# A change to a kernel

A Trainium2 kernel in raw Bass. Each change is traced through the code before it is run; then its result is given, and at the end why.

## The inputs

From the reference program:

~~~python
D_MODEL = 1024
BATCH = 1
SEQ = 512
DEPTH = 2
CTX_LEN = 256
GRID_W = 64
W_BRANCH = 512
N_BRANCH = 3
N_HEADS = 8
N_KV_HEADS = 2
GROUP = N_HEADS // N_KV_HEADS
HEAD_DIM = 64
ROPE_FREQS = HEAD_DIM // 4
ROPE_BASE = 10000.0
Q_BLOCK = 128
ATTN_SCALE = HEAD_DIM ** -0.5
HYENA_ORDER = 2
FILTER_EMB = 33
FILTER_BANDS = (FILTER_EMB - 1) // 2
FILTER_HIDDEN = 64
HYENA_TARGET = 1e-2
FAST_DECAY_PCT = 0.3
SLOW_DECAY_PCT = 1.5
MIN_DECAY = math.log(HYENA_TARGET) / SLOW_DECAY_PCT
MAX_DECAY = math.log(HYENA_TARGET) / FAST_DECAY_PCT
EPS = 1e-6
A_COLS = 4 * W_BRANCH
H_COLS = 4 * W_BRANCH
Q_COLS = N_HEADS * HEAD_DIM
KV_COLS = N_KV_HEADS * HEAD_DIM
H_OFF = A_COLS
C_OFF = H_OFF + H_COLS
K_OFF = C_OFF + Q_COLS
V_OFF = K_OFF + KV_COLS
Z_OFF = V_OFF + KV_COLS
G_OFF = Z_OFF + W_BRANCH
IN_COLS = G_OFF + N_BRANCH * D_MODEL
kernel_name = 'hybrid_conv_hyena_gqa_dit_block'
_drawn_inputs = setup_inputs
def setup_inputs(seed: int = 0) -> dict:
    key = jax.random.key(seed)
    ks = jax.random.split(key, 22)
    f32 = jnp.float32
    nrm = lambda k, shape, s: jax.random.normal(k, shape, f32) * s
    return {
        'x': nrm(ks[0], (BATCH, SEQ, D_MODEL), 1.0),
        'c': nrm(ks[1], (BATCH, D_MODEL), 1.0),
        'ctx': nrm(ks[2], (BATCH, CTX_LEN, D_MODEL), 1.0),
        'c_ctx': nrm(ks[3], (D_MODEL,), 1.0),
        'norm_g': 1.0 + nrm(ks[4], (DEPTH, D_MODEL), 0.02),
        'w_mod': nrm(ks[5], (DEPTH, D_MODEL, 3 * D_MODEL), 0.5 * D_MODEL ** -0.5),
        'b_mod': nrm(ks[6], (DEPTH, 3 * D_MODEL), 0.02),
        'w_in': nrm(ks[7], (DEPTH, D_MODEL, IN_COLS), D_MODEL ** -0.5),
        'conv_a': nrm(ks[8], (DEPTH, 3, W_BRANCH), 3 ** -0.5),
        'conv_h': nrm(ks[9], (DEPTH, 3, 3 * W_BRANCH), 3 ** -0.5),
        'filt_w1': nrm(ks[10], (DEPTH, FILTER_EMB, FILTER_HIDDEN), FILTER_EMB ** -0.5),
        'filt_b1': nrm(ks[11], (DEPTH, FILTER_HIDDEN), 0.02),
        'filt_w2': nrm(ks[12], (DEPTH, FILTER_HIDDEN, FILTER_HIDDEN), FILTER_HIDDEN ** -0.5),
        'filt_b2': nrm(ks[13], (DEPTH, FILTER_HIDDEN), 0.02),
        'filt_w3': nrm(ks[14], (DEPTH, FILTER_HIDDEN, HYENA_ORDER * 2 * W_BRANCH), FILTER_HIDDEN ** -0.5),
        'filt_b3': nrm(ks[15], (DEPTH, HYENA_ORDER * 2 * W_BRANCH), 0.02),
        'filt_freq': 1.0 + nrm(ks[16], (DEPTH, 2, FILTER_HIDDEN), 0.1),
        'hyena_bias': nrm(ks[17], (DEPTH, HYENA_ORDER, W_BRANCH), 0.5),
        'q_norm_g': 1.0 + nrm(ks[18], (DEPTH, HEAD_DIM), 0.02),
        'k_norm_g': 1.0 + nrm(ks[19], (DEPTH, HEAD_DIM), 0.02),
        'w_branch': nrm(ks[20], (DEPTH, N_BRANCH, W_BRANCH, D_MODEL), W_BRANCH ** -0.5),
        'w_out': nrm(ks[21], (DEPTH, D_MODEL, D_MODEL), D_MODEL ** -0.5),
    }
def setup_inputs(seed=0):
    import zlib
    import numpy as np
    out = dict(_drawn_inputs(seed))
    spreads = {}
    factors = {'ctx': 8.0,
     'c_ctx': 3.853,
     'norm_g': 7.014,
     'b_mod': 3.115,
     'filt_w1': 3.404,
     'filt_b1': 8.0,
     'filt_w2': 3.196,
     'filt_b2': 8.0,
     'filt_w3': 3.877,
     'filt_b3': 59.463,
     'filt_freq': 8.0,
     'q_norm_g': 64.0,
     'k_norm_g': 64.0}
    for name, (base, spread) in spreads.items():
        noise = np.random.default_rng([zlib.crc32(name.encode()), seed]).standard_normal(out[name].shape)
        drawn = base * np.exp(spread * noise) if base else spread * noise
        out[name] = __import__('jax').numpy.asarray(drawn.astype(out[name].dtype))
    for name, factor in factors.items():
        out[name] = (out[name] * factor).astype(out[name].dtype)
    return out
~~~

## The kernel

This version passes the check below. Parts that the changes do not touch are left out, as marked.

~~~python
import concourse.bass as bass
from concourse import mybir
from contextlib import ExitStack, contextmanager
D = 1024
KD = D // 128
SEQ, CTX = 512, 256
DEPTH = 2
WB = 512
CB = WB // 128
NH, NKV, HD = 8, 2, 64
FEMB, FHID = 33, 64
EPS = 1e-6
# ... lines 13 to 21 left out
LOOP = 18
MODS = 6
LMODS = 5
# ... lines 25 to 31 stand in the diff
NV = 94
C1, C2 = 6.28125, 0.0019350051879882812
C3 = 6.283185307179586 - C1 - C2
MAGIC = 12582912.0
PI_IN = 3.1415925
def build(nc, d_stream, d_mod, d_cc, d_x, d_ctx, d_vec, d_fw1, d_fw2, d_w3, d_feats, d_dec, d_tab, d_rope,
# ... lines 38 to 42 left out
    def at(name, shape, kb, dt=f32):
        return nc.alloc_sbuf_tensor_at(name, shape, dt, offset=BASE + int(kb * K))
# ... lines 45 to 71 left out
    ya = at("ya", [128, CB, SEQ], 85)
    ya_lo = at("ya_lo", [128, CB, SEQ], 85, f32r)
    vb = at("vb", [128, CB, SEQ], 93)
    zs = at("zs", [128, CB, SEQ], 101)
# ... lines 76 to 80 left out
    feats = at("feats", [FEMB, SEQ], 85)
    arg = at("arg", [FHID, SEQ], 87)
    turn = at("turn", [FHID, SEQ], 89)
    h1 = at("h1", [FHID, SEQ], 91)
    fw1 = at("fw1", [FEMB, FHID], 93)
    fw2 = at("fw2", [FHID, FHID], 93.5)
# ... lines 87 to 101 left out
    h2 = at("h2", [FHID + 1, SEQ], 169)
# ... lines 103 to 146 left out
    sg = at("sg", [128, 2, SEQ], 157)
    tg = at("tg", [128, 2, SEQ], 161)
    ctx = ExitStack()
    with ctx:
# ... lines 151 to 159 left out
        s_dve = sem("s_dve")
# ... lines 161 to 172 left out
        class Job:
            def __init__(self, name, layer, who, full, first_unit):
                self.name, self.layer, self.who, self.full, self.u0 = name, layer, who, full, first_unit
                self.L = SEQ if who == 0 else CTX
# ... lines 177 to 180 left out
                self.nk = SEQ + CTX if who == 0 else CTX
                self.k0 = 0 if who == 0 else SEQ
                self.kt = self.nk // 128
                L, T, FT, full = self.L, self.T, self.FT, self.full
                steps, nt = NH * T, 6 if full else 2
                self.total = dict(xin=16 * (layer == 0 or who == 1), sq=8, msq=7, msd=nt - 1, ms=1, nmsd=1, nms=1, rt=1, rs=1, nrt=1, nrs=1, rbc=1, xt=8,  hh=8, hl=8,
                                  qraw=nt, rsx=1, qsq=nt - 1, qn=nt - 1, qbc=nt - 1)
# ... lines 188 to 194 stand in the diff
                        qk=steps, mx=steps, ex=steps, rd=steps, tp=steps, ph=steps, pl=steps,
                        rt2=steps // 2, rb=steps // 2, pv=steps // 2, oout=steps // 2, yc=1, bh=CB + 2, bl=CB + 2, et=KD, em=KD,
                        sg=2 + 2 * KD, pm=2 + 2 * KD, mg=KD, gh=KD, gl=KD, xo=KD)
                self.prefix = "" if full else f"{name}_"
# ... lines 199 to 205 left out
            def s(self, name):
                assert name in self.total, name
                return sems[self.prefix + name]
            def at(self, name, value):
                return self.s(name), value + self.base[name]
        u = 0
        jobs = []
        for name, layer, who, full in (("c0", 0, 1, True), ("x0", 0, 0, True), ("c1", 1, 1, False), ("x1", 1, 0, True)):
            jobs.append(Job(name, layer, who, full, u))
            u += U_LAYER if full else 4
        N_UNITS = u
        c0, x0, c1, x1_ = jobs
# ... lines 218 to 223 stand in the diff
        h_of = lambda j: (hc_hi, hc_lo) if j is c1 else (h_hi, h_lo)
        def gated_unit(j, r, f):
# ... lines 226 to 229 left out
        def first_units(j, s):
            steps = NH * j.T
            weight = [(q + 1) % 2 * (q < steps - 2) if j.who == 0 else int(q < steps - 1) for q in range(steps)]
# ... lines 233 to 260 left out
        def _(sp):
# ... lines 262 to 286 left out
            for j in jobs:
                if j.full:
                    segment(d_stream[j.layer], 0, j.u0, U_LAYER)
                else:
                    segment(d_stream[j.layer], U_QKV, j.u0, 4)
# ... lines 292 to 294 left out
        def _(pool):
# ... lines 296 to 302 left out
            nc.gpsimd.memset(heads2[0:HD, 0:1], 1.0).then_inc(s_const, 1)
            pool.wait_ge(s_const, 5)
# ... lines 305 to 310 stand in the diff
                    pool.wait_ge(*prev.at("bl", CB + 2))
                if j is not x1_:
# ... lines 313 to 323 stand in the diff
                    pool.wait_ge(*prev.at("gl", KD))
                else:
                    pool.wait_ge(s_mused, KD)
                pool.dma_start(dec[:, 0:T, :], d_dec[j.who]).then_inc(j.s("dec"), 16)
                pool.dma_start(w3s[:, :, :], d_w3[ly, 0]).then_inc(j.s("w3"), 16)
# ... lines 329 to 334 stand in the diff
                L, T, ly = j.L, j.T, j.layer
                G = nc.gpsimd
                for r in range(4):
# ... lines 338 to 340 left out
                    if r == 1:
                        pool.wait_ge(*j.at("kgen", 2 * T))
                        pool.dma_start(w3s[:, :, :], d_w3[ly, 1]).then_inc(j.s("w3"), 16)
                if j.who == 0:
# ... lines 345 to 347 left out
                if j is x1_:
                    pool.wait_ge(*x0.at("stored", 16 * KD))
                pool.dma_start(xr[:, :, 0:L], source(j)).then_inc(j.s("xr"), 16)
                for nx in after[j]:
                    start(nx)
                for nx in after[j]:
                    if nx.full:
# ... lines 355 to 363 left out
        def _(act):
            chain = Chain(act, s_act)
            def split_hi(n, i=0, per=0):
# ... lines 367 to 372 left out
                nc.scalar.activation(w_hi[:, n % RING, :], raw[:, n % RAW, :], ACT.Copy).then_inc(s_hi, 1)
            def used(n, i=0, per=0):
                act.wait_ge(s_used, n + 1 + i * per)
            def square(j, k):
                if j is x1_:
                    act.wait_ge(*x0.at("xo", k + 1))
                else:
                    act.wait_ge(*j.at("xin", 16))
                slots = (2, 4)[j.who]
                if k >= slots:
# ... lines 383 to 393 stand in the diff
            def modulate(j, k):
                if k == 0 and before[j] is not None:
                    act.wait_ge(*before[j].at("mg", KD))
                act.wait_ge(*j.at("xt", k + 1))
                nc.scalar.activation(h_of(j)[0][:, k, 0:j.L], xt[:, j.who, k % 2, 0:j.L], ACT.Identity,
                                     bias=modv[:, j.layer, k, j.who:j.who + 1]).then_inc(j.s("hh"), 1)
            def out_of_psum(j, ti, u, raw_rows, squares):
                L = j.L
                for half in range(2):
                    split_hi(u + 2 * ti + half)
                used(u + 2 * ti + 1)
                if ti == 1:
                    nc.scalar.activation(vx[:, j.k0:j.k0 + L], ps[:, 1, 0:L], ACT.Copy).then_inc(j.s("qraw"), 1)
                else:
                    m = 0 if ti == 0 else ti - 1
                    nc.scalar.activation(raw_rows[:, m, 0:L], ps[:, ti, 0:L], ACT.Copy).then_inc(j.s("qraw"), 1)
                    act.wait_ge(*j.at("qraw", ti + 1))
                    nc.scalar.activation(squares[:, m, 0:L], raw_rows[:, m, 0:L], ACT.Square).then_inc(j.s("qsq"), 1)
            def head_roots(j, n, spread_rows):
                act.wait_ge(*j.at("ms", 1))
                nc.scalar.activation(rs[:, 0:n], ms[:, 0:n], ACT.Sqrt).then_inc(j.s("rt"), 1)
                act.wait_ge(*j.at("rs", 1))
                nc.scalar.activation(spread_rows[:, 0:n, :], rs[:, 0:n].rearrange("p (a o) -> p a o", o=1)
# ... lines 417 to 424 stand in the diff
            act.wait_ge(s_mused, KD)
            nc.scalar.activation(mrow[:, :, :], ps[0:2, 0:6, :], ACT.Copy).then_inc(s_mrow, 1)
            for n in range(LEAD):
                split_hi(n - LEAD)
            for j in full_jobs:
                L, T, Lh, FT, ly, who = j.L, j.T, j.Lh, j.FT, j.layer, j.who
                for k in range(KD):
                    if j is x1_ and k == KD // 2:
                        for ti in range(2):
                            out_of_psum(c1, ti, c1.u0, qraw_c, qsq_c)
                    if j is not x0:
                        modulate(j, k)
                act.sem_inc(j.s("eva"), 9)
                if before[j] is not None:
                    act.wait_ge(*before[j].at("stored", 16 * KD))
                tw = j.TW // CB
                with act.Fori(0, 2, 1) as i:
                    for ti in range(9):
                        sub = ti // 4
                        for half in range(2):
# ... lines 445 to 447 left out
                        if ti == 8:
                            nc.scalar.activation(zs[:, bass.ds(i + 2, 1), 0:L].rearrange("p o l -> p (o l)"), bank, ACT.Silu)\
                              .then_inc(j.s("eva"), 1)
                        elif ti % 4 == 3:
                            nc.scalar.activation(szh[:, 0:L], bank, ACT.Silu).then_inc(j.s("eva"), 1)
                        else:
                            act.wait_ge(*j.at("cv", 6 * i + (3 * sub + 1)))
                            nc.scalar.activation(pads[:, 1 + ti % 4, 1:L + 1], bank, ACT.Copy).then_inc(j.s("eva"), 1)
                        if ti in (2, 6):
                            act.wait_ge(*j.at("tab", 16))
                            nc.scalar.activation(tab_hi[:, bass.ds(i * (2 * tw) + sub * tw, tw)], traw[:, bass.ds(i * (2 * tw) + sub * tw, tw)],
                                                 ACT.Copy).then_inc(j.s("tabh"), 1)
# ... lines 460 to 464 left out
                def gated(r, f):
                    n = gated_unit(j, r, f)
                    if f == 4:
                        used(n + 1)
                        nc.scalar.activation(zs[:, r, 0:L], ps[:, 6, 0:L], ACT.Silu).then_inc(j.s("ze"), 1)
                    if f == 0:
                        used(n + 1)
                        if r:
                            act.wait_ge(*j.at("ya", r))
                        nc.scalar.activation(pa[:, 0:L], ps[:, 6, 0:L], ACT.Copy).then_inc(j.s("fva"), 1)
                    if f == 3:
                        used(n + 1)
                        act.wait_ge(*j.at("fvd", 2 * r + 2))
                        nc.scalar.activation(pa[:, 0:L], ps[:, 7, 0:L], ACT.Silu).then_inc(j.s("fva"), 1)
# ... lines 479 to 482 left out
                def last_modulation(n):
                    if j is not c0 or LMOD_STEPS[n] is None:
                        return
                    kind, q = LMOD_STEPS[n]
                    if kind == P:
                        for m in (q + 3, q + 4):
                            if LMODS <= m < 3 * KD:
                                modulation_load(m)
                    else:
                        act.wait_ge(s_lmused, KD * (q + 1))
                        nc.scalar.activation(lmrow[:, :, :], ps[0:2, 2:4, :], ACT.Copy).then_inc(s_lmrow, 1)
# ... lines 494 to 498 left out
                for r in range(4):
                    for tt in range(T):
                        act.wait_ge(*j.at("kt", r * T + tt + 1))
                        nc.scalar.activation(kp_hi[:, tt, :], kt[:, tt % 2, :], ACT.Copy).then_inc(j.s("kh"), 1)
# ... lines 503 to 510 left out
                    for ft in range(FT):
# ... lines 512 to 514 left out
                        nc.scalar.activation(e_sb[:, :], ps[:, 2 * ft, :], ACT.Copy).then_inc(j.s("ke"), 1)
# ... lines 516 to 520 left out
                    for ft in range(FT):
# ... lines 522 to 525 left out
                        nc.scalar.activation(e_sb[:, :], ps[:, 2 * ft, :], ACT.Copy).then_inc(j.s("ue"), 1)
# ... lines 527 to 535 left out
                        nc.scalar.activation(y_hi[:, :, :, :].rearrange("p a b c -> p (a b c)"),
                                             p1[:, :, :, :].rearrange("p a b c -> p (a b c)"), ACT.Copy).then_inc(j.s("yh"), 1)
# ... lines 538 to 548 left out
                for ti in range(6):
                    out_of_psum(j, ti, uq, qraw, qsq)
                    if ti < CB:
                        act.wait_ge(*j.at("ya", ti + 1))
                        nc.scalar.activation(ya_hi[ti][:, 0:L], ya[:, ti, 0:L], ACT.Copy).then_inc(j.s("bh"), 1)
# ... lines 554 to 567 left out
                act.wait_ge(*(j.at("qr", 1) if who == 0 else j.at("qn", 1)))
# ... lines 569 to 573 left out
                def queries(m):
                    act.wait_ge(*(j.at("qr", m + 1) if who == 0 else j.at("qn", m + 1)))
                    for e in range(2):
                        rows = slice(64 * e, 64 * e + 64)
                        nc.scalar.activation(q_hl[rows, 2 * (m - 1) + e, 0:L], qn[m][rows, 0:L], ACT.Copy).then_inc(j.s("ksp"), 1)
# ... lines 579 to 582 left out
                nc.scalar.activation(v_hi[:, 0:j.kt, :].rearrange("p a c -> p (a c)"),
                                     ps[:, 0:2, :].rearrange("p a c -> p (a c)")[:, 0:j.nk], ACT.Copy).then_inc(j.s("vh"), 1)
# ... lines 585 to 592 left out
                def hi_of_p(s):
# ... lines 594 to 597 left out
                    nc.scalar.activation(pt_hi[:, grp % 2, 0:j.kt, 128 * q:128 * q + 128],
                                         ps[:, 4:6, :].rearrange("p a c -> p (a c)")[:, 0:j.nk].rearrange("p (a c) -> p a c", c=128),
                                         ACT.Copy).then_inc(j.s("ph"), 1)
                def spread(grp):
# ... lines 602 to 604 left out
                    nc.scalar.activation(rb[:, grp % 2, :], ps[:, 6, 256:512], ACT.Copy).then_inc(j.s("rb"), 1)
                exps(0)
                for s in range(steps):
# ... lines 608 to 612 left out
                    if queries_at(j, s - 1):
                        queries(queries_at(j, s - 1))
# ... lines 615 to 626 stand in the diff
                            split_hi(ug + 3 * n + half, i, 6)
                        used(ug + 3 * n + 1, i, 6)
                        act.wait_ge(*j.at("pm", 2 * i + (n + 1)))
                        nc.scalar.activation(sg[:, n, 0:L], ps[:, n, 0:L], ACT.Tanh, scale=0.5).then_inc(j.s("sg"), 1)
                        split_hi(ug + 3 * n + 2, i, 6)
                    act.wait_ge(*j.at("mg", i + 1))
                    nc.scalar.activation(mg_hi[:, bass.ds(i, 1), 0:L].rearrange("p o l -> p (o l)"),
                                         mg[:, bass.ds(i, 1), 0:L].rearrange("p o l -> p (o l)"), ACT.Copy, scale=0.5).then_inc(j.s("gh"), 1)
                for nx in after[j]:
                    if nx is not x1_:
                        square(nx, 0)
                        square(nx, 1)
                for d in range(KD):
                    for half in range(2):
                        split_hi(ug + U_G + 2 * d + half)
                    for nx in after[j]:
                        if nx is not x1_:
                            for k in range(2 * d + 2, 2 * d + 4):
                                if k < KD:
                                    square(nx, k)
                            if d == 3:
# ... lines 648 to 656 stand in the diff
                                modulate(nx, k)
                if x1_ in after[j]:
                    square(x1_, KD - 1)
                for nx in after[j]:
                    if nx is not x1_:
                        for k in range(6, KD):
                            modulate(nx, k)
                    else:
                        root(x1_)
        @block.vector
        def _(dve):
# ... lines 668 to 686 left out
            def arguments(j, layer):
                L = j.L
                dve.wait_ge(*j.at("fm", layer + 1))
# ... lines 690 to 695 stand in the diff
                for part in (C1, C2, C3):
                    chain(V.scalar_tensor_tensor(out=arg[:, 0:L], in0=turn[:, 0:L], scalar=-part, in1=arg[:, 0:L],
                                                 op0=ALU.mult, op1=ALU.add))
                V.tensor_scalar(arg[:, 0:L], arg[:, 0:L], PI_IN, -PI_IN, ALU.min, ALU.max).then_inc(j.s("fa"), 1)
                dve.wait_ge(*j.at("fa", layer + 1))
            def norm(j):
                T, w = j.T, j.who
# ... lines 703 to 706 left out
            def modulate(j, k):
                L, w, ly = j.L, j.who, j.layer
                if k == 0:
                    dve.wait_ge(*j.at("rbc", 1))
                    if j is not x1_:
# ... lines 712 to 714 left out
                V.scalar_tensor_tensor(out=xt[:, w, k % 2, 0:L], in0=x_of(j)[:, k, 0:L], scalar=gain[:, ly, k, w:w + 1],
# ... lines 716 to 720 left out
            def modulate_low(j, k):
                L, w, ly = j.L, j.who, j.layer
                dve.wait_ge(*j.at("hh", k + 1))
                V.scalar_tensor_tensor(out=h_of(j)[1][:, k, 0:L], in0=xt[:, w, k % 2, 0:L], scalar=modv[:, ly, k, w:w + 1],
                                       in1=h_of(j)[0][:, k, 0:L].bitcast(f32), op0=ALU.add, op1=ALU.subtract).then_inc(j.s("hl"), 1)
            def head_norms(j, n):
                dve.wait_ge(*j.at("msd", 1 if j is c1 else 5))
                V.tensor_scalar(ms[:, 0:n], ps[:, 5 if j is c1 else 6, 0:n], 1.0 / HD, EPS, ALU.mult, ALU.add).then_inc(j.s("ms"), 1)
                dve.wait_ge(*j.at("ms", 1))
                rsqrt(n, rs, ms, nu, j.at("rt", 1), j.at("rs", 1))
            def head_normed(j, m, rows, bank):
                dve.wait_ge(*j.at("qbc", m + 1))
                L = j.L
                dst = kx[:, SEQ:SEQ + L] if (m == 0 and j.who == 1) else qn[m][:, 0:L]
                c = V_KG if m == 0 else V_QG
                V.scalar_tensor_tensor(out=dst, in0=rows[:, m, 0:L], scalar=vec[:, j.layer, c:c + 1],
# ... lines 737 to 744 stand in the diff
                for w in range(2):
                    chain(V.scalar_tensor_tensor(out=gain[:, ly, :, w], in0=modv[:, ly, KD:2 * KD, w], scalar=1.0,
                                                 in1=vec[:, ly, V_NG:V_NG + KD], op0=ALU.add, op1=ALU.mult))
# ... lines 748 to 753 left out
            for j in full_jobs:
                L, T, Lh, FT, ly, who = j.L, j.T, j.Lh, j.FT, j.layer, j.who
                def col(c, rows=slice(0, 128)):
                    return vec[rows, ly, c:c + 1]
                for k in range(KD):
                    if j is x1_ and k == KD // 2:
                        for n in range(4):
                            split_lo(c1.u0 + n)
                    if j is not x0:
                        modulate(j, k)
                if j.full:
                    dve.wait_ge(*j.at("hl", KD))
                    if before[j] is not None:
                        dve.wait_ge(*before[j].at("stored", 16 * KD))
# ... lines 768 to 771 left out
                    dve.sem_inc(j.s("cv"), 1)
# ... lines 773 to 783 left out
                    with chain.loop(2, 2 * (2 + 2 + 3)) as i:
                        for ti in range(9):
# ... lines 786 to 790 left out
                            if ti in (2, 6):
                                dve.wait_ge(*j.at("tabh", i * 2 + (sub + 1)))
                                part = bass.ds(i * (2 * tw) + sub * tw, tw)
                                V.tensor_tensor(tab_lo[:, part], traw[:, part], tab_hi[:, part].bitcast(f32), ALU.subtract)\
                                 .then_inc(j.s("tabl"), 1)
                            if ti == 8:
                                continue
                            dve.wait_ge(*j.at("eva", 9 * i + (9 + ti + 1)))
# ... lines 799 to 804 left out
                            else:
                                V.tensor_tensor(row_of(x12[:, 1]), y2[:, 0:L], szh[:, 0:L], ALU.mult).then_inc(j.s("cv"), 1)
                    dve.wait_ge(*j.at("cv", 1 + 3 * CB))
                    dve.wait_ge(*j.at("tabl", CB))
# ... lines 809 to 813 left out
                    def gated(r, f):
                        n = gated_unit(j, r, f)
                        y = ya[:, r, 0:L]
                        if f == 1:
                            used(n + 1)
                            dve.wait_ge(*j.at("fva", 2 * r + 1))
                            V.tensor_tensor(pa[:, 0:L], pa[:, 0:L], ps[:, 7, 0:L], ALU.mult).then_inc(j.s("fvd"), 1)
                            dve.wait_ge(*j.at("fvd", 2 * r + 1))
                            w0, w1, w2 = [col(V_CONV + t * CB + r) for t in range(3)]
                            chain(V.tensor_scalar(y, pa[:, 0:L], w1, None, ALU.mult))
                            chain(V.scalar_tensor_tensor(out=y[:, 1:L], in0=pa[:, 0:L - 1], scalar=w0, in1=y[:, 1:L], op0=ALU.mult, op1=ALU.add))
                            chain(V.scalar_tensor_tensor(out=y[:, 0:L - 1], in0=pa[:, 1:L], scalar=w2, in1=y[:, 0:L - 1], op0=ALU.mult, op1=ALU.add))
                        elif f == 2:
                            used(n + 1)
                            V.tensor_tensor(y, y, ps[:, 6, 0:L], ALU.mult).then_inc(j.s("fvd"), 1)
                            dve.wait_ge(*j.at("fvd", 2 * r + 2))
                        elif f == 3:
                            dve.wait_ge(*j.at("fva", 2 * r + 2))
                            V.tensor_tensor(y, y, pa[:, 0:L], ALU.mult).then_inc(j.s("ya"), 1)
                    def last_modulation(n):
                        if j is not c0 or LMOD_STEPS[n] is None or LMOD_STEPS[n][0] == P:
                            return
                        g = LMOD_STEPS[n][1]
                        dve.wait_ge(s_lmcol, g + 1)
                        b = vec[:, 1, V_BM + KD * g:V_BM + KD * g + KD]
                        chain(V.tensor_tensor(modv[:, 1, KD * g:KD * g + KD, 0], ps[:, 2, 0:2 * KD:2], b, ALU.add))
                        V.tensor_tensor(modv[:, 1, KD * g:KD * g + KD, 1], ps[:, 2, 1:2 * KD:2], b, ALU.add).then_inc(s_lmv, 1)
                        dve.wait_ge(s_lmv, g + 1)
                        if g == 1:
                            gains(1)
                    gated_units(0, 0)
                    dve.wait_ge(*j.at("dec", 16))
                    for r in range(4):
# ... lines 847 to 889 left out
                        for ft in range(FT):
# ... lines 891 to 914 left out
                                            y_hi[:, :, :, :].rearrange("p a b c -> p (a b c)").bitcast(f32), ALU.subtract)\
                             .then_inc(j.s("yl"), 1)
# ... lines 917 to 923 stand in the diff
                            c = 2 * ch + ct
                            chain(V.tensor_scalar(zt[:, ct, 0:L].rearrange("p (two i) -> p two i", two=2), by_parity(vb[:, c, 0:L]),
                                                  col(V_HB + CB * o + c), None, ALU.mult))
                        dve.wait_ge(*j.at("yi", (r + 1) * FT))
                        for ct in range(2):
# ... lines 929 to 934 left out
                            if ct == 0:
                                chain(ins)
# ... lines 937 to 942 stand in the diff
                nm = 5
                for n in range(U_Q):
                    split_lo(uq + n)
                    if n % 2 == 1 and n // 2 < CB:
                        k = n // 2
                        dve.wait_ge(*j.at("bh", k + 1))
                        V.tensor_tensor(ya_lo[:, k, 0:L], ya[:, k, 0:L], ya_hi[k][:, 0:L].bitcast(f32), ALU.subtract).then_inc(j.s("bl"), 1)
# ... lines 950 to 1019 left out
                def out_of(grp):
# ... lines 1021 to 1023 left out
                    to = slice(64 * (h % 2), 64 * (h % 2) + 64)
# ... lines 1025 to 1045 left out
                for n, src in enumerate((vb, zs)):
                    if n == 1:
                        dve.wait_ge(*j.at("ze", 2))
                        V.tensor_tensor(zs[:, :, 0:L], oT[:, :, 0:L], zs[:, :, 0:L], ALU.mult).then_inc(j.s("yc"), 1)
                        dve.wait_ge(*j.at("yc", 1))
                    dve.wait_ge(*j.at("bh", CB + n + 1))
                    V.tensor_tensor(b_of(j)[1][:, n, :, 0:L], src[:, :, 0:L], b_of(j)[0][:, n, :, 0:L].bitcast(f32), ALU.subtract).then_inc(j.s("bl"), 1)
                ug = j.u0 + U_GATES
                dve.sem_inc(j.s("pm"), 2)
                dve.wait_ge(*j.at("bl", CB + 2))
                with chain.loop(KD, 1) as i:
                    row = mg[:, bass.ds(i, 1), 0:L].rearrange("p o l -> p (o l)")
                    for n in range(2):
# ... lines 1059 to 1061 left out
                        dve.wait_ge(*j.at("sg", 2 * i + (n + 3)))
# ... lines 1063 to 1072 left out
                    V.scalar_tensor_tensor(out=mg_lo[:, bass.ds(i, 1), 0:L].rearrange("p o l -> p (o l)"), in0=row, scalar=0.5,
                                           in1=mg_hi[:, bass.ds(i, 1), 0:L].rearrange("p o l -> p (o l)").bitcast(f32),
                                           op0=ALU.mult, op1=ALU.subtract).then_inc(j.s("gl"), 1)
                dve.wait_ge(*j.at("xr", 16))
                for d in range(KD):
                    for half in range(2):
                        split_lo(ug + U_G + 2 * d + half)
                    used(ug + U_G + 2 * d + 1)
                    V.scalar_tensor_tensor(out=xr[:, d, 0:L], in0=ps[:, d % 4, 0:L], scalar=modv[:, ly, 2 * KD + d, who:who + 1],
                                           in1=xr[:, d, 0:L], op0=ALU.mult, op1=ALU.add).then_inc(j.s("xo"), 1)
# ... lines 1083 to 1092 stand in the diff
                                modulate(nx, k)
                for nx in after[j]:
                    if nx is not x1_:
                        for k in range(6, KD):
                            modulate(nx, k)
                    else:
                        norm(x1_)
        @block.tensor
        def _(pe):
# ... lines 1102 to 1114 left out
            def hidden(j, layer):
                if layer == 0:
                    pe.wait_ge(*j.at("fil", 48))
                    MM(ps[0:FHID, 6, 0:j.L], fw1[:, :], feats[:, 0:j.L], start=True, stop=True).then_inc(j.s("fm"), 1)
                else:
                    pe.wait_ge(*j.at("fs", 1))
                    MM(ps[0:FHID, 6, 0:j.L], fw2[:, :], h1[:, 0:j.L], start=True, stop=True).then_inc(j.s("fm"), 1)
# ... lines 1122 to 1147 left out
            for k in range(KD):
                pe.wait_ge(s_mw[k % MODS], 16 * (k // MODS + 1))
                for b in range(6):
                    ins = MM(ps[0:2, b, :], cs[:, k, :], mw[k % MODS][:, 512 * b:512 * b + 512], start=(k == 0), stop=(k == KD - 1))
# ... lines 1152 to 1163 stand in the diff
            ins.then_inc(s_mcol, 1)
            for j in full_jobs:
                L, T, Lh, FT, ly, who = j.L, j.T, j.Lh, j.FT, j.layer, j.who
                H = lambda k: h_hi[:, k, 0:L]
                Hl = lambda k: h_lo[:, k, 0:L]
                if j is x1_:
                    pe.wait_ge(*c1.at("hl", KD))
                    for ti in range(2):
                        tile(c1.u0 + 2 * ti, ps[:, ti, 0:CTX], lambda k: hc_hi[:, k, 0:CTX], lambda k: hc_lo[:, k, 0:CTX])
                    pe.wait_ge(*c1.at("qraw", 2))
                pe.wait_ge(*j.at("fs", 2))
                pe.wait_ge(*j.at("hl", KD // 2))
                if j.full:
                    with pe.Fori(0, 2, 1) as i:
                        for ti in range(9):
                            pe.wait_ge(*j.at("eva", 9 * i + (9, 2, 3, 4, 5, 6, 7, 8, 10)[ti]))
                            for half in range(2):
                                if ti == 0 and half == 1:
# ... lines 1182 to 1184 left out
                    pe.wait_ge(*j.at("eva", 9 + 18))
# ... lines 1186 to 1188 left out
                    def gated(r, f, halves=(0, 1)):
                        if f == 0 and r in (1, 2):
                            pe.wait_ge(*j.at("ze", r))
                        if f == 4:
                            pe.wait_ge(*j.at("fvd", 2 * r + 2))
                        if f in (0, 1) and r:
                            pe.wait_ge(*j.at("fvd" if f == 0 else "fva", 2 * r))
                        if f in (2, 3):
                            pe.wait_ge(*j.at("fva" if f == 2 else "fvd", 2 * r + 1))
                        for half in halves:
                            unit(gated_unit(j, r, f) + half, ps[:, 6 + f % 2, 0:L], lambda k: H(4 * half + k), lambda k: Hl(4 * half + k),
                                 half == 0, half == 1)
                    pe.wait_ge(*j.at("tabl", CB))
# ... lines 1202 to 1219 left out
                    def filters(r):
                        pe.wait_ge(*j.at("w3", 16 * (r // 2 + 1)))
                        if r:
                            pe.wait_ge(*j.at("uuse", r * FT))
# ... lines 1224 to 1230 stand in the diff
                        kind, q = LMOD_STEPS[n]
                        if kind == TURN:
                            pe.wait_ge(s_lmrow, q + 1)
                            for t in range(KD):
                                ins = nc.tensor.transpose(ps[:, 2, 2 * t:2 * t + 2], lmrow[:, t // 4, 128 * (t % 4):128 * (t % 4) + 128],
                                                          ident[0:2, 0:2])
                            ins.then_inc(s_lmcol, 1)
                            return
                        for m in (q, q + 1):
                            k = m % KD
                            if k == 0 and m:
                                pe.wait_ge(s_lmv, m // KD)
                            pe.wait_ge(s_lmw[m % LMODS], 16 * (m // LMODS + 1))
# ... lines 1244 to 1250 stand in the diff
                        if r:
                            pe.wait_ge(*j.at("fin", r))
                        for tt in range(T):
                            magnitudes(r, tt)
                            if tt == 0:
                                gated(r, 2)
                                last_modulation(5 * r)
                        last_modulation(5 * r + 1)
                        if j is x1_ and r == 0:
# ... lines 1260 to 1276 left out
                        gated(r, 3, (0,))
                        pe.wait_ge(*j.at("kuse", (r + 1) * FT))
                        pe.wait_ge(*j.at("ul", (r + 1) * (T // 2)))
                        for ft in range(FT):
                            transform(ft, lambda tt, c: u_hi[:, tt, :], lambda tt, c: u_lo[:, tt, :], "uf")
# ... lines 1282 to 1292 stand in the diff
                                    for cs_ in range(2):
                                        ins = mm3(ps[:, 4 + ct, par * Lh:par * Lh + Lh], y_hi[:, par, cs_, 128 * ct:128 * ct + 128],
                                                  y_lo[:, par, cs_, 128 * ct:128 * ct + 128], inv(tab_hi, cs_, ft, par),
# ... lines 1296 to 1301 stand in the diff
                nm = 5
                pe.wait_ge(*j.at("fvd", 2 * CB))
# ... lines 1304 to 1310 left out
                pe.wait_ge(*j.at("fva", 2 * CB))
                def first_branch(e):
                    d, q = e // 3, e % 3
                    n = j.u0 + U_FIRST + e
                    if q == 2:
                        pe.wait_ge(*j.at("bl", CB))
# ... lines 1317 to 1340 left out
                pe.wait_ge(*j.at("ze", 2))
# ... lines 1342 to 1395 left out
                with pe.Fori(0, KD, 1) as i:
                    for n in range(2):
                        pe.wait_ge(*j.at("sg", 2 * i + (n + 1)))
                        tile(ug + 3 * n, ps[:, n, 0:L], H, Hl, i, 6)
                        pe.wait_ge(*j.at("pm", 2 * i + (n + 1)))
# ... lines 1401 to 1409 stand in the diff
                    for half in range(2):
                        if d == 0:
                            pe.wait_ge(*j.at("gl", 4 * half + 4))
# ... lines 1413 to 1419 stand in the diff
                                if k < KD:
                                    squares(nx, k)
                            if d == 4:
                                norm_rows(nx)
                        elif d >= 2:
                            squares(nx, d - 2)
                if x1_ in after[j]:
                    squares(x1_, KD - 2)
                    squares(x1_, KD - 1)
                    norm_rows(x1_)
def _tables(L):
# ... lines 1431 to 1435 left out
    FT = Lh // 128
# ... lines 1437 to 1445 left out
    feats = np.concatenate([t[:, None], np.cos(wb), np.sin(wb)], axis=1).astype(f)
# ... lines 1447 to 1465 left out
        for half in range(2):
# ... lines 1467 to 1470 left out
def kernel(x, c, ctx, c_ctx, norm_g, w_mod, b_mod, w_in, conv_a, conv_h, filt_w1, filt_b1, filt_w2, filt_b2, filt_w3, filt_b3,
# ... lines 1472 to 1475 left out
    A = np.asarray
# ... lines 1477 to 1496 left out
        for c0 in (KO, VO, QO, QO + 128, QO + 256, QO + 384):
# ... lines 1498 to 1525 left out
    arrays = dict(
# ... lines 1527 to 1529 left out
        fw1=A(filt_w1), fw2=A(filt_w2), w3=np.ascontiguousarray(np.stack(w3)),
# ... lines 1531 to 1542 left out
~~~

## The check

Each version is built for the chip and then run in the instruction-level simulator with its race detector on. The run must end, and the outputs must be finite and agree with the reference within bounds. A version can fail by a data race, a semaphore race, a deadlock, NaN or inf, wrong values, a read of memory that it has not written, or a refusal by the build. The simulator fills memory that was never written with NaN and refuses most reads of bytes that still belong to an earlier tile. The race detector takes semaphore waits and drains, with what follows from them, as order. Queue order serves between TensorE's matmuls and transposes, except in the row-tile case below; on another engine it does not order a compute instruction's write after an earlier compute instruction's read, whatever the distance. It also counts as data races, when nothing orders them, two engines on one PSUM bank and 32-partition quadrant, reads included; two matmuls from different row tiles of one tiling mode into one bank and quadrant; and two Pool instructions in which different Q7 cores both read or both write the same 16 partitions, the cores being counted from each operand's start partition. A wait on an engine's compute instruction covers its earlier compute instructions. Most reads of SBUF or PSUM bytes last written under another tensor's name are refused, padding included.

## Change 1, to the kernel above

~~~diff
--- before.py
+++ after.py
@@ -25,7 +25,7 @@
 P, TURN = "loads", "turn"
 LMOD_STEPS = [(P, 0), None, (P, 2), (P, 4), None,
               (P, 6), (TURN, 0), (P, 8), (P, 10), None,
-              (P, 12), None, (P, 14), (TURN, 1), None,
+              (P, 12), None, (P, 14), None, (TURN, 1),
               (P, 16), None, (P, 18), (P, 20), (P, 22),
               (TURN, 2)]
 V_NG, V_BM, V_CONV, V_HB, V_QG, V_KG, V_FIL = 0, 8, 32, 80, 88, 89, 90
@@ -188,7 +188,7 @@
                 if full:
                     self.total.update(
                         fil=48, tab=16, dec=16, w3=32, rope=16 * (who == 0), xr=16, stored=16 * KD,
-                        tabh=CB, tabl=CB, fm=2, fa=2, fs=2, eva=9 + 18, ze=2, cv=1 + 3 * CB, fva=2 * CB, fvd=2 * CB, ya=CB,
+                        tabh=CB, tabl=CB, fm=2, fa=2, fs=2, h2=2 * (name == "x0"), eva=9 + 18, ze=2, cv=1 + 3 * CB, fva=2 * CB, fvd=2 * CB, ya=CB,
                         kgen=4 * T, kd=4 * T, kt=4 * T, kh=4 * T, kl=4 * T, kab=4 * T, ksum=4 * T, kn=4, kf=4 * FT, ke=4 * FT, kuse=4 * FT,
                         ut=2 * T, uh=2 * T, ul=2 * T, uf=4 * FT, ue=4 * FT, uuse=4 * FT, eo=4 * FT, yh=4 * FT, yl=4 * FT,
                         yi=4 * FT, fin=4, qr=5 * (who == 0), ksp=12, ksl=12, vt=1, vh=1, vl=1,
@@ -218,6 +218,7 @@
         full_jobs = (c0, x0, x1_)
         before = {c0: None, x0: c0, c1: x0, x1_: x0}
         after = {c0: (x0,), x0: (c1, x1_), x1_: ()}
+        h2_early = lambda half: zs[0:FHID, half, CTX:SEQ]
         x_of = lambda j: xr if j is x1_ else xb_c if j is c1 else xb
         sq_of = lambda j, k: (sq_x[:, k % 2, :], sq_c[:, k % 4, :])[j.who]
         b_of = lambda j: ((b_hi, b_lo), (bc_hi, bc_lo))[j.who]
@@ -305,6 +306,10 @@
             nc.gpsimd.memset(heads2[HD:128, 1:2], 1.0).then_inc(s_const, 1)
             def source(j):
                 return ((d_x, d_ctx), (d_x1, d_ctx1))[j.layer][j.who]
+            def filter_inputs(j):
+                pool.dma_start(feats[:, 0:j.L], d_feats[j.who]).then_inc(j.s("fil"), 16)
+                pool.dma_start(fw1[:, :], d_fw1[j.layer]).then_inc(j.s("fil"), 16)
+                pool.dma_start(fw2[:, :], d_fw2[j.layer]).then_inc(j.s("fil"), 16)
             def start(j):
                 L, T, ly, prev = j.L, j.T, j.layer, before[j]
                 if prev is not None:
@@ -313,11 +318,8 @@
                     if j is c1:
                         pool.wait_ge(*c0.at("stored", 16 * KD))
                     pool.dma_start(x_of(j)[:, :, 0:L], source(j)).then_inc(j.s("xin"), 16)
-                if not j.full:
-                    return
-                pool.dma_start(feats[:, 0:L], d_feats[j.who]).then_inc(j.s("fil"), 16)
-                pool.dma_start(fw1[:, :], d_fw1[ly]).then_inc(j.s("fil"), 16)
-                pool.dma_start(fw2[:, :], d_fw2[ly]).then_inc(j.s("fil"), 16)
+                if j.full and j is not x0:
+                    filter_inputs(j)
             def filter_tables(j):
                 T, ly, prev = j.T, j.layer, before[j]
                 if prev is not None:
@@ -329,6 +331,8 @@
             def tables(j):
                 pool.dma_start(traw[:, 0:j.TW], d_tab[j.who]).then_inc(j.s("tab"), 16)
             start(c0)
+            pool.wait_ge(*c0.at("fm", 2))
+            filter_inputs(x0)
             filter_tables(c0)
             tables(c0)
             for j in full_jobs:
@@ -383,11 +387,15 @@
                     act.wait_ge(*j.at("msq", k - slots + 1))
                 nc.scalar.activation(sq_of(j, k), x_of(j)[:, k, 0:j.L], ACT.Square).then_inc(j.s("sq"), 1)
             def sine(j, layer):
-                if layer == 1 and before[j] is not None:
+                if layer == 1 and j is x1_:
                     act.wait_ge(*before[j].at("gl", KD))
                 act.wait_ge(*j.at("fa", layer + 1))
-                to = h1[:, 0:j.L] if layer == 0 else h2[0:FHID, 0:j.L]
-                nc.scalar.activation(to, arg[:, 0:j.L], ACT.Sin).then_inc(j.s("fs"), 1)
+                if layer == 0:
+                    nc.scalar.activation(h1[:, 0:j.L], arg[:, 0:j.L], ACT.Sin).then_inc(j.s("fs"), 1)
+                elif j is x0:
+                    nc.scalar.activation(h2_early(slice(0, 2)), arg[:, :].rearrange("p (a c) -> p a c", a=2), ACT.Sin).then_inc(j.s("fs"), 1)
+                else:
+                    nc.scalar.activation(h2[0:FHID, 0:j.L], arg[:, 0:j.L], ACT.Sin).then_inc(j.s("fs"), 1)
             def root(j):
                 act.wait_ge(*j.at("nms", 1))
                 nc.scalar.activation(nrs[:, j.who, 0:j.T], nms[:, j.who, 0:j.T], ACT.Sqrt).then_inc(j.s("nrt"), 1)
@@ -417,8 +425,9 @@
                                      .to_broadcast([128, n, HD]), ACT.Copy).then_inc(j.s("rsx"), 1)
             act.wait_ge(s_cdma, 32)
             nc.scalar.activation(cs[:, :, :], cc[:, :, :], ACT.Silu).then_inc(s_cs, 1)
-            sine(c0, 0)
-            sine(c0, 1)
+            for j in (c0, x0):
+                sine(j, 0)
+                sine(j, 1)
             for k in range(KD):
                 square(c0, k)
             root(c0)
@@ -615,12 +624,12 @@
                     for e in first_units(j, s):
                         first_branch(e)
                 spread(steps // 2 - 1)
+                act.sem_inc(j.s("sg"), 2)
                 for n, src in enumerate((vb, zs)):
                     if n == 1:
                         act.wait_ge(*j.at("yc", 1))
                     nc.scalar.activation(b_of(j)[0][:, n, :, 0:L], src[:, :, 0:L], ACT.Copy).then_inc(j.s("bh"), 1)
                 ug = j.u0 + U_GATES
-                act.sem_inc(j.s("sg"), 2)
                 with act.Fori(0, KD, 1) as i:
                     for n in range(2):
                         for half in range(2):
@@ -648,9 +657,13 @@
                                 root(nx)
                         elif d:
                             square(nx, d - 1)
-                        if nx.full and d == 1:
+                        if nx is x0 and d == 1:
+                            act.wait_ge(*j.at("gl", KD))
+                            for half in range(2):
+                                nc.scalar.activation(h2[0:FHID, CTX * half:CTX * half + CTX], h2_early(half), ACT.Copy).then_inc(nx.s("h2"), 1)
+                        if nx is x1_ and d == 1:
                             sine(nx, 0)
-                        if nx.full and d == 4:
+                        if nx is x1_ and d == 4:
                             sine(nx, 1)
                         if nx is not x1_ and d >= 5:
                             for k in (2 * d - 10, 2 * d - 9):
@@ -690,6 +703,8 @@
                 col = lambda c: vec[0:FHID, j.layer, c:c + 1]
                 if layer == 1:
                     dve.wait_ge(*j.at("fs", 1))
+                elif j is x0:
+                    dve.wait_ge(*c0.at("fs", 2))
                 chain(V.tensor_scalar(arg[:, 0:L], ps[0:FHID, 6, 0:L], col(V_FIL + 2 * layer), col(V_FIL + 2 * layer + 1), ALU.add, ALU.mult))
                 chain(V.tensor_scalar(turn[:, 0:L], arg[:, 0:L], 1.0 / 6.283185307179586, MAGIC, ALU.mult, ALU.add))
                 chain(V.tensor_scalar(turn[:, 0:L], turn[:, 0:L], -MAGIC, None, ALU.add))
@@ -737,8 +752,9 @@
                                        in1=ps[:, bank, 0:L], op0=ALU.mult, op1=ALU.mult).then_inc(j.s("qn"), 1)
                 dve.wait_ge(*j.at("qn", m + 1))
             dve.wait_ge(s_cdma, 32)
-            for layer in range(2):
-                arguments(c0, layer)
+            for j in (c0, x0):
+                for layer in range(2):
+                    arguments(j, layer)
             chain(V.memset(h2[FHID:FHID + 1, :], 1.0))
             norm(c0)
             def gains(ly):
@@ -917,7 +933,7 @@
                             dve.wait_ge(*j.at("yl", r * FT + ft + 1))
                             if ft == 0:
                                 gated(r, 3)
-                                for n in (2, 3, 4):
+                                for n in (2, 3):
                                     last_modulation(5 * r + n)
                         by_parity = lambda a: a.rearrange("p (i two) -> p two i", two=2)
                         for ct in range(2):
@@ -937,6 +953,7 @@
                             else:
                                 ins.then_inc(j.s("fin"), 1)
                                 dve.wait_ge(*j.at("fin", r + 1))
+                        last_modulation(5 * r + 4)
                 last_modulation(20)
                 dve.wait_ge(*j.at("ya", CB))
                 uq = j.u0 + U_QKV
@@ -1083,10 +1100,11 @@
                     for nx in after[j]:
                         if nx.full and d == 0:
                             chain(V.memset(h2[FHID:FHID + 1, :], 1.0))
-                            arguments(nx, 0)
+                            if nx is x1_:
+                                arguments(nx, 0)
                         if nx is not x1_ and d == 3:
                             norm(nx)
-                        if nx.full and d == 3:
+                        if nx is x1_ and d == 3:
                             arguments(nx, 1)
                         if nx is not x1_ and d >= 5:
                             for k in (2 * d - 10, 2 * d - 9):
@@ -1152,12 +1170,17 @@
                 ins.then_inc(s_mused, 1)
                 if k == 3:
                     hidden(c0, 0)
+                if k == 4:
+                    hidden(c0, 1)
                 if k == 6:
-                    hidden(c0, 1)
+                    pe.wait_ge(*c0.at("fa", 2))
+                    hidden(x0, 0)
+                if k == 7:
+                    hidden(x0, 1)
             for k in range(KD):
                 squares(c0, k)
             norm_rows(c0)
-            pe.wait_ge(*c0.at("fa", 2))
+            pe.wait_ge(*x0.at("fa", 2))
             pe.wait_ge(s_mrow, 1)
             for t in range(24):
                 ins = nc.tensor.transpose(ps[:, 6, 2 * t:2 * t + 2], mrow[:, t // 4, 128 * (t % 4):128 * (t % 4) + 128], ident[0:2, 0:2])
@@ -1224,7 +1247,6 @@
                         for tt in range(T):
                             MM(ps[:, tt, :], h2[:, 128 * tt:128 * tt + 128], w3s[:, r % 2, :], start=True, stop=True)\
                               .then_inc(j.s("kgen"), 1)
-                        gated(r, 0)
                     def last_modulation(n):
                         if j is not c0 or LMOD_STEPS[n] is None:
                             return
@@ -1244,7 +1266,10 @@
                             for b in range(2):
                                 ins = MM(ps[0:2, 2 + b, :], cs[:, k, :], lmw[m % LMODS][:, 512 * b:512 * b + 512], start=(k == 0), stop=(k == KD - 1))
                             ins.then_inc(s_lmused, 1)
+                    if j is x0:
+                        pe.wait_ge(*j.at("h2", 2))
                     filters(0)
+                    gated(0, 0)
                     for r in range(4):
                         o, ch = r // 2, r % 2
                         gated(r, 1)
@@ -1282,11 +1307,14 @@
                         gated(r, 3, (1,))
                         if r < 2:
                             gated(r, 4)
-                        for n in (2, 3, 4):
+                        if FT == 1 and r < 3:
+                            filters(r + 1)
+                        for n in (2, 3):
                             last_modulation(5 * r + n)
                         for ft in range(FT):
-                            if ft == FT - 1 and r < 3:
+                            if ft == FT - 1 and r < 3 and FT > 1:
                                 filters(r + 1)
+                                gated(r + 1, 0)
                             pe.wait_ge(*j.at("yl", r * FT + ft + 1))
                             for ct in range(2):
                                 for par in range(2):
@@ -1296,6 +1324,9 @@
                                                   inv(tab_lo, cs_, ft, par), ft == 0 and cs_ == 0 and par == 0,
                                                   ft == FT - 1 and cs_ == 1, shared=True)
                             ins.then_inc(j.s("yi"), 1)
+                        if FT == 1 and r < 3:
+                            gated(r + 1, 0)
+                        last_modulation(5 * r + 4)
                     pe.wait_ge(*j.at("fin", 4))
                     last_modulation(20)
                 uq = j.u0 + U_QKV
@@ -1401,9 +1432,8 @@
                         pe.wait_ge(*j.at("bl", CB + n + 1))
                         unit(ug + 3 * n + 2, ps[:, 4 + n, 0:L], lambda k: b_of(j)[0][:, n, k, 0:L], lambda k: b_of(j)[1][:, n, k, 0:L], True, True, i, 6)
                 pe.wait_ge(*j.at("mg", KD))
-                for nx in after[j]:
-                    if nx.full:
-                        hidden(nx, 0)
+                if x1_ in after[j]:
+                    hidden(x1_, 0)
                 for d in range(KD):
                     if d >= 4:
                         pe.wait_ge(*j.at("xo", d - 3))
@@ -1413,7 +1443,7 @@
                         unit(ug + U_G + 2 * d + half, ps[:, d % 4, 0:L], lambda k: mg_hi[:, 4 * half + k, 0:L], lambda k: mg_lo[:, 4 * half + k, 0:L],
                              half == 0, half == 1)
                     for nx in after[j]:
-                        if nx.full and d == 2:
+                        if nx is x1_ and d == 2:
                             hidden(nx, 1)
                         if nx is not x1_:
                             for k in range(2 * d, 2 * d + 2):
~~~

### Trace

1. Hunks in order.
- `LMOD_STEPS`: `(TURN, 1)` moves from index 13 to 14.
- New semaphore `h2`, total 2 for x0 and 0 for c0 and x1.
- `h2_early`: zs[0:64, half, 256:512].
- Pool: `filter_inputs`; x0's three loads move to just after `c0.at("fm", 2)`.
- ACT: x0's sines follow c0's; layer 1 goes to `h2_early`; a two-part copy to h2 comes at d == 1; `sem_inc(sg, 2)` moves ahead of the bh copies.
- DVE: x0's arguments move to the front; `last_modulation(5*r+4)` goes after `fin`.
- PE: hidden calls at k = 3, 4, 6, 7 (bank 6); a wait on `h2`; `gated(r+1, 0)` leaves `filters`; for FT == 1 the order changes.

2. Semaphore values. `at` adds a base and x0 follows c0, so fil is 48 then 96, fm, fa and fs are 1, 2 then 3, 4. The x0 loads are issued only after fm reaches 2, and fm 1 already needed fil 48, so c0's fil wait cannot be met by x0's increments. The x1 bases are unchanged. The summing lines are left out, but every printed use fits them.

3. Can the early loads overwrite live inputs? `hidden(c0,0)` reads feats and fw1; `hidden(c0,1)` reads fw2 and h1. A wait on fm 2 covers both matmuls. PE reaches k == 4 without x0's loads, so Pool is released, and `hidden(x0,0)` then waits for fil 96. No cycle arises.

4. Bank 6 by hand. At k=3 PE writes it and DVE reads it (fa 1); ACT raises fs 1. At k=4 `hidden(c0,1)` waits for fs 1. At k=6 `c0.at("fa", 2)` covers the second DVE read. At k=7 fs 3 follows fa 3. Before the 24 transposes stands `x0.at("fa", 2)`, that is fa 4. The modulation matmuls use banks 0 to 5. Each reader is closed before the next writer.

5. SBUF scratch. `arguments(x0,0)` overwrites arg after `dve.wait_ge(*c0.at("fs", 2))`, so ACT's last read is done. `arguments(x0,1)` waits for x0's fs 1. h1 is rewritten by ACT after fa 3, which follows fm 3, which covers `hidden(c0,1)`. Later ya (85 to 93 KiB) overlays all of this: DVE's first ya write follows a wait on fva, a later ACT instruction than `sine(x0,1)`, and DVE has itself waited for fm 4.

6. Does c0 disturb the parked values? They occupy columns 256 to 511 of blocks 0 and 1. Printed c0 accesses to zs are `0:L` with L = 256: the `eva` Silu into blocks 2 and 3, the `ze` Silu, the `yc` product and the bh and bl reads. None touches these columns. The activation shapes are [64, 2, 256] on both sides. Whether a tensor of another name overlies 102 to 103 or 104 to 105 KiB stands in left-out lines. If the modulation weights did, the write would still follow fm 4, issued behind every modulation matmul.

7. Parking to h2. ACT waits for `gl` KD, then copies half 0 to columns 0:256 and half 1 to 256:512, exact in fp32. The ACT read of an earlier ACT write is ordered through DVE, whose gl depends on later ACT work. PE's c0 filter reads are long past through the same chain. x0's `ze` Silu later overwrites blocks 0 and 1; it waits on `used`, which PE raises after `pe.wait_ge(*j.at("h2", 2))`, so that write after read is ordered too.

8. Row 64 of h2. DVE still does the memset at d == 0, but the old arguments, fa, fs chain is gone. PE's `hl` wait for x0 comes from later DVE instructions and covers the memset. The removed layer-1 wait on `gl` is replaced by the earlier one at d == 1.

9. c0's order with FT = 1, T = 2. PE at r=0 runs `filters(1)`, steps 2 and 3, the inverse products, `gated(1,0)`, then step 4. Unit order is unchanged. `filters` writes banks 0 and 1 behind `uuse`; modulation uses 2 and 3; the inverse uses 4 and 5.
Could delaying `gated(r+1,0)` past the yl wait deadlock? ACT's f == 0 step waits for `ya`, which DVE raises in `gated(r,3)` only after yl, so ACT could not have sat there before y_hi. DVE's splits for that unit had to precede its yi wait in the passing order, because PE then ran the unit before yi; they still do.

10. TURN 1. At r=2 PE runs index 12 (m = 14, 15), so lmused reaches 16 before the inverse; ACT's copy waits for that alone. PE runs index 14 after `gated(3,0)`, waits for lmrow 2 and raises lmcol 2. DVE has passed fin 3 and waits for lmcol 2, then raises lmv 2. PE at index 15 has m = 16, waits for lmv 2, and so does not overwrite bank 2 early. At r=3 index 19 (m = 22, 23) follows yi, still before index 20's TURN 2. ACT's call sites are left out; its index-14 wait needs only index 12. Index 12 now follows `filters(3)`, which needs `uuse` 3, a use of the transform rather than of yi.

11. The earlier `sg` increment releases the gate tile into bank 0 before ACT's yc wait; the one into bank 1 still waits for `pm`. Does a reader remain? The intervening ACT copies read SBUF. If scores lie in the low banks, which the left-out lines decide, the last probability transposes follow their exp and max. Visible late reads are 4:6 (`ph`) and 6 (`rb`). Banks 4 and 5 are still guarded by `pm` and `bl`. Where `out_of` reads is not printed; nothing printed puts it in 0 or 1.

12. The x1 path keeps its hidden, sine and arguments positions and its `gl` wait; c1 is not full and gets no filter loads.

13. No printed line yields a failure. The riskiest new access is the long-lived data in zs, closed by c0's `0:L` slices and by the `h2` wait. Left-out aliases and bank choices remain the uncertainty. The forecast is a pass.

Verdict before the run: it passes the check (chance of passing: 77 in 100).

### Result

The version passed the check.

## Why change 1 passed

A near version failed with a data race:

~~~text
RaceCondition: Single-core race (core 0)
WRITE(arg_98) without proper synchronization with prior op READ(arg_98) which is Activation instruction #3, but this WRITE is only synchronized with Activation instructions through #2.
Prior Instruction I-1052 : ACT Activation wait:S[s_fa]>=2 out=[dt.float32@h2_118_set:[[512, 64], [1, 256]]] in=[dt.float32@arg_98_set:[[512, 64], [1, 256]], 0, 1, 0] func=ActivationFunctionType.Sin  update:S[s_fs]++1
[cut]
~~~

From that version to this one:

~~~diff
--- before.py
+++ after.py
@@ -704,4 +704,6 @@
                 if layer == 1:
                     dve.wait_ge(*j.at("fs", 1))
+                elif j is x0:
+                    dve.wait_ge(*c0.at("fs", 2))
                 chain(V.tensor_scalar(arg[:, 0:L], ps[0:FHID, 6, 0:L], col(V_FIL + 2 * layer), col(V_FIL + 2 * layer + 1), ALU.add, ALU.mult))
                 chain(V.tensor_scalar(turn[:, 0:L], arg[:, 0:L], 1.0 / 6.283185307179586, MAGIC, ALU.mult, ALU.add))
~~~

The easiest place to break is `arg`. The startup loop `for j in (c0, x0)` reuses this single buffer for two streams. ACT's layer-1 Sin for c0 reads it, and DVE's `arguments(x0, 0)` then overwrites it.

The only new line that orders the two is `dve.wait_ge(*c0.at("fs", 2))`. The Sin's own increment is `fs`, so value 2 means that the read is done.

The near version lacks exactly that `elif` branch. Its message names a write of `arg_98` against Activation instruction #3, a Sin that waits for `s_fa` >= 2 and writes `h2`, with DVE synchronized only through #2. Counting ACT's printed instructions, #1 is the Silu into `cs`, #2 is `sine(c0, 0)` and #3 is `sine(c0, 1)`. DVE's last wait on ACT was `fs` 1, which is #2.

The wait for `fm` 3 does not help. PE issues `hidden(x0, 0)` after `c0.at("fa", 2)` and `fil` 96, and both can be met while that Sin is still reading.

The deciding rule is in the message: a write must be synchronized with the prior read. The Trainium skill's overview agrees that engines run in parallel and synchronize only through semaphores. How the near version behaves on a chip is not run.

The trace in hindsight. The forecast was right. Step 5 decided it: it named the overwrite of `arg` and closed it with `c0.at("fs", 2)`, the line that the near version lacks.

Step 2 rested partly on the unprinted base summing. Step 6 left overlays of zs open. Steps 9 and 10 inferred the order of splits and ACT's call sites from left-out code, and step 11 did the same for late readers of banks 0 and 1. The pass settles these for the simulator only.

To carry over. When a one-time preamble becomes a loop that reuses a scratch buffer, check that the second trip's first write waits for the first trip's last read on the other engine; a wait on the matmul that feeds the write need not cover that read.
